# A change to a kernel

A Trainium2 kernel in raw Bass. Each change is traced through the code before it is run; then its result is given, and at the end why.

## The inputs

From the reference program:

~~~python
D_MODEL = 1024
BATCH = 1
SEQ = 256
DEPTH = 2
N_EVEN = (DEPTH + 1) // 2
N_ODD = DEPTH // 2
DEEPNORM_ALPHA = (2 * DEPTH) ** 0.25
DEEPNORM_BETA = (8 * DEPTH) ** -0.25
LN_EPS = 1e-5
RMS_EPS = 1e-6
SWA_HEADS = 8
SWA_KV_HEADS = 2
SWA_HEAD_DIM = 64
SWA_WINDOW = 128
SWA_BLOCK = 128
ROPE_DIM = SWA_HEAD_DIM // 4
ROPE_THETA = 500000.0
DN_HEADS = 4
DN_HEAD_DIM = 128
DN_CONV = 4
DN_CHUNK = 64
DN_QKV = 3 * DN_HEADS * DN_HEAD_DIM
EVEN_SPLITS = (SWA_HEADS * SWA_HEAD_DIM, SWA_KV_HEADS * SWA_HEAD_DIM, SWA_KV_HEADS * SWA_HEAD_DIM,
               DN_HEADS * DN_HEAD_DIM, DN_HEADS * DN_HEAD_DIM, DN_HEADS * DN_HEAD_DIM,
               DN_HEADS * DN_HEAD_DIM, DN_HEADS, DN_HEADS)
EVEN_PROJ = sum(EVEN_SPLITS)
MIX_WIDTH = SWA_HEADS * SWA_HEAD_DIM + DN_HEADS * DN_HEAD_DIM
SSM_D_INNER = 2 * D_MODEL
SSM_HEAD_DIM = 64
SSM_HEADS = SSM_D_INNER // SSM_HEAD_DIM
SSM_GROUPS = 4
SSM_STATE = 128
SSM_CONV = 4
SSM_CHUNK = 128
FFN_DIM = 2816
N_EXPERTS = 8
~~~

The reference program's inputs, by name, type and shape:

~~~text
x: float32 [1, 256, 1024]
ln_g: float32 [2, 2, 1024]
ln_b: float32 [2, 2, 1024]
even_w_in: float32 [1, 1024, 2824]
swa_sinks: float32 [1, 8]
dn_conv_w: float32 [1, 4, 1536]
dn_a_log: float32 [1, 4]
dn_dt_bias: float32 [1, 4]
dn_norm_w: float32 [1, 128]
even_w_out: float32 [1, 1024, 1024]
ssm_w_in: float32 [1, 1024, 5152]
ssm_conv_w: float32 [1, 4, 3072]
ssm_conv_b: float32 [1, 3072]
ssm_dt_bias: float32 [1, 32]
ssm_a_log: float32 [1, 32]
ssm_d: float32 [1, 32]
ssm_norm_w: float32 [1, 2048]
ssm_w_out: float32 [1, 2048, 1024]
ffn_w_gate: float32 [1, 1024, 2816]
ffn_w_up: float32 [1, 1024, 2816]
ffn_w_down: float32 [1, 2816, 1024]
moe_w_router: float32 [1, 1024, 8]
moe_b_router: float32 [1, 8]
moe_w_gate: float32 [1, 8, 1024, 3584]
moe_w_up: float32 [1, 8, 1024, 3584]
moe_w_down: float32 [1, 8, 3584, 1024]
~~~

## The kernel

This version passes the check below. Parts that the changes do not touch are left out, as marked.

~~~python
from contextlib import ExitStack
import numpy as np
import concourse.bass as bass
from concourse import mybir
ALU = mybir.AluOpType
ACT = mybir.ActivationFunctionType
F32 = mybir.dt.float32
BF16 = mybir.dt.bfloat16
F32R = mybir.dt.float32r
I32 = mybir.dt.int32
U32 = mybir.dt.uint32
AX = mybir.AxisListType.X
P = 128
SEQ = 256
TT = SEQ // P
D = 1024
KD = D // P
DEPTH = 2
ALPHA = (2 * DEPTH) ** 0.25
LN_EPS, RMS_EPS = 1e-5, 1e-6
# ... lines 21 to 32 left out
SI = 2048
SH, SD, SG, SN = 32, 64, 4, 128
NX = SI // P
NXBC = NX + 2 * SG
# ... lines 37 to 46 left out
RING = 4
PIECE = 2048
RAW = 7
CUT = 3
RAW_D = 6
# ... lines 52 to 68 left out
PROJ = []
# ... lines 70 to 72 left out
N2 = N1 + len(PROJ)
N_OUT = NX // 2
# ... lines 75 to 114 left out
def build(nc, dram, out, limit=99):
    with ExitStack() as ctx:
        def sb(name, shape, dt=F32):
            return ctx.enter_context(nc.sbuf_tensor(name, [P] + shape, dt))
        sems = {}
        def sem(name):
            if name not in sems:
                sems[name] = ctx.enter_context(nc.semaphore(name))
            return sems[name]
        ps = ctx.enter_context(nc.psum_tensor("ps", [P, 8, 512], F32))
# ... lines 125 to 128 left out
        ones = sb("ones", [P])
        x_tok = sb("x_tok", [TT, D])
# ... lines 131 to 150 left out
        nhalf = sb("nhalf", [TT])
        eps_rms = sb("eps_rms", [1])
# ... lines 153 to 155 left out
        raw = sb("raw", [RAW, PIECE])
        w_hi = sb("w_hi", [CUT, PIECE], F32R)
        w_lo = sb("w_lo", [CUT, PIECE], F32R)
# ... lines 159 to 166 left out
        with ExitStack() as late:
            y_hi = late.enter_context(nc.sbuf_tensor("y_hi", [P, NX, SEQ], F32R))
# ... lines 169 to 197 left out
        def ssm_nw(j):
            return pcol[:, P + CONV * NDN + j:P + CONV * NDN + j + 1]
# ... lines 200 to 209 left out
        CUT_END = RAW * PIECE + 2 * CUT * PIECE + 2 * KD * SEQ - RING * SLOT
        top = [0]
        def take(*shape, at=None):
            n = int(np.prod(shape))
            if at is not None:
                top[0] = at
            a = arena[:, top[0]:top[0] + n]
            top[0] += n
            assert top[0] <= 27200, top[0]
            if len(shape) == 2:
                a = a.rearrange("p (a b) -> p a b", b=shape[1])
            if len(shape) == 3:
                a = a.rearrange("p (a b c) -> p a b c", b=shape[1], c=shape[2])
            return a
# ... lines 224 to 250 left out
        qT = take(4, SEQ)
        s = take(AH, 384, at=0)
        kT = take(SEQ)
# ... lines 254 to 276 left out
        xdt = take(TT, SI, at=0)
        xdec = take(SI)
        Btok = take(SG * SN)
        state = take(SI)
        seg = take(2, 8, P)
        MT = take(2, 8, P)
        cb = take(8, P)
        xbcT = take(NXBC, SEQ, at=CUT_END)
# ... lines 285 to 292 stand in the diff
            return (xT_hi, xT_lo)[k.start // KD][:, k.start % KD:k.start % KD + k.stop - k.start, :]
        sz = take(TT, SH)
        sdt = take(TT, SH)
        saz = take(TT, SH)
        se2 = take(TT, SH)
        dA = take(TT, SH)
        sea = take(SH)
# ... lines 300 to 305 stand in the diff
            return ap.unsqueeze(1).to_broadcast([P, n, ap.shape[1]])
        def slot(i):
            return ring[:, i * SLOT:(i + 1) * SLOT]
        w_in0, w_out0 = dram["even_w_in"][0], dram["even_w_out"][0]
        w_in1, w_out1 = dram["ssm_w_in"][0], dram["ssm_w_out"][0]
        def cols(w, a, n):
            return w.rearrange("(k p) n -> p k n", p=P)[:, :, a:a + n]
        def rows(w, a, n):
            return w.rearrange("(k p) n -> p k n", p=P)[:, a:a + n, :]
        pieces0 = {n: cols(w_in0, B0 + 2 * P * q, 2 * P) for q, n in enumerate(N_DN)}
        for n, at, width in ((N_GATE, G0, 512), (N_Q, Q0, 512), (N_KV, K0, 256)):
# ... lines 317 to 323 stand in the diff
        d_lo_made = sem("dense_lo_made")
        d_piece_used = sem("dense_piece_used")
        def piece_size(n):
            return PIECE // 2 if isinstance(n, int) and N_KV <= n < N0 else PIECE
        def raw_before(i):
            return 16 * len(range(i, NPRE, RAW_D)) if i < RAW_D else 0
        block = ctx.enter_context(nc.Block())
        @block.sync
        def _(sp):
            sp.dma_start(x_tok[:, 0, :], dram["x"][0, 0:P, :]).then_inc(sem("x_loaded"), 16)
# ... lines 334 to 337 left out
            def unit(src, i):
                fill(slot(i)[:, :].rearrange("p (k n) -> p k n", n=D), src, loaded[i])
            wg, wu, wd = dram["ffn_w_gate"][0], dram["ffn_w_up"][0], dram["ffn_w_down"][0]
            def piece(n, i, src):
                sp.wait_ge(d_lo_made, n + 1)
                k, width = src.shape[1], src.shape[2]
                sp.dma_start(raw[:, i, 0:k * width].rearrange("p (k n) -> p k n", k=k), src).then_inc(raw_loaded[i], 16)
# ... lines 345 to 348 left out
            sp.sem_inc(d_lo_made, RAW_D)
            for n in range(N0):
                piece(n, n % RAW_D, pieces0[n])
                if n == RAW_D - 1:
# ... lines 353 to 355 left out
            sp.wait_ge(d_lo_made, RAW_D + N0)
            unit(*out_units[0])
            sp.wait_ge(d_piece_used, CUT + N0)
            unit(*out_units[1])
            if limit < 2:
# ... lines 361 to 371 left out
            piece(N1 - 1, (N1 - 1) % RAW_D, d_piece(FSTEPS - 1))
            if limit < 3:
# ... lines 374 to 383 left out
            for i in range(RAW):
                if i < RAW_D:
                    sp.wait_ge(d_lo_made, RAW_D + (NPRE - 1 - (NPRE - 1 - i) % RAW_D) + 1)
                sp.sem_inc(lo_made, 1)
            def load_piece(e, it, n, j, what, half):
# ... lines 389 to 394 left out
                sp.dma_start(raw[:, i, :].rearrange("p (k n) -> p k n", k=src.shape[1]), src).then_inc(raw_loaded[i], 16)
# ... lines 396 to 423 left out
            more = sp.value_load(over[0:1, 0:1].bitcast(I32), min_val=0, max_val=SEQ)
# ... lines 425 to 432 left out
        def _(pool):
            pool.memset(ones[:, :], 1.0).then_inc(sem("pool_set"), 1)
            pool.memset(zerob[:, :], 0.0).then_inc(sem("pool_set"), 1)
            pool.memset(nhalf[:, :], -0.5).then_inc(sem("pool_set"), 1)
# ... lines 437 to 446 left out
            small(prow_b[CONV * NDN:CONV * NDN + NX, :], dram["ssm_norm_w"][0].rearrange("(j p) -> j p", p=P))
            small(prow_b[CONV * NDN + NX:CONV * NDN + NX + NXBC, :], dram["ssm_conv_b"][0].rearrange("(j p) -> j p", p=P))
            small(prow_a[0:CONV * NXBC, :], dram["ssm_conv_w"][0].rearrange("k (j p) -> (k j) p", p=P))
# ... lines 450 to 456 left out
            pool.wait_ge(d_lo_made, RAW_D + CUT)
            small(w_dt[:, :, :], cols(w_in1, SI + NXBC * P, SH), "params_loaded")
# ... lines 459 to 463 left out
            def join(n):
                pool.wait_ge(sem("xT_lo_made"), 4 * (n + 1))
                pool.tensor_tensor(xT[:, :, :], xT_hi[:, :, :].bitcast(F32), xT_lo[:, :, :].bitcast(F32), ALU.add
                                   ).then_inc(sem("xT_joined"), 1)
            join(0)
            for n in range(2 * DEPTH):
                if n >= limit:
                    break
# ... lines 472 to 479 stand in the diff
            act.dma_start(x_tok[:, 1, :], dram["x"][0, P:2 * P, :]).then_inc(sem("x_loaded"), 16)
            def load_ln(n):
                act.wait_ge(sem("ln_done"), TT * n)
                act.dma_start(ln_gb[:, 0], dram["ln_g"][n // 2][n % 2].partition_broadcast(P)).then_inc(sem("ln_loaded"), 16)
                act.dma_start(ln_gb[:, 1], dram["ln_b"][n // 2][n % 2].partition_broadcast(P)).then_inc(sem("ln_loaded"), 16)
            def turn_high(n):
                for b in range(4):
                    t, q = b // 2, b % 2
                    act.wait_ge(sem("x_turned"), 4 * n + b + 1)
                    act.copy(xT_hi[:, 4 * q:4 * q + 4, t * P:(t + 1) * P], ps[:, b, :].rearrange("p (k t) -> p k t", k=4)
                             ).then_inc(sem("xT_hi_made"), 1)
            def dense_high(n, i, c, rounds):
                act.wait_ge(raw_loaded[i], 16 * rounds)
                act.wait_ge(d_piece_used, n + 1)
                size = piece_size(n)
                act.copy(w_hi[:, c, 0:size], raw[:, i, 0:size]).then_inc(sem("dense_hi_made"), 1)
            def turn_copies(n, quarters):
                for b in quarters:
                    t, q = b // 2, b % 2
                    act.wait_ge(sem("x_turned"), 4 * n + b + 1)
                    act.copy(xT[:, 4 * q:4 * q + 4, t * P:(t + 1) * P], ps[:, b, :].rearrange("p (k t) -> p k t", k=4)
                             ).then_inc(sem("xT_copied"), 1)
            act_step = [0]
            def link(ins):
                act_step[0] += 1
                ins.then_inc(sem("act_step"), 1)
                act.wait_ge(sem("act_step"), act_step[0])
            turn_high(0)
            for n in range(CUT):
                dense_high(n, n, n, 1)
            for m in range(N0):
                n = m + CUT
                if n < N0:
                    dense_high(n, n % RAW_D, n % CUT, n // RAW_D + 1)
# ... lines 514 to 517 left out
                if m == N_GATE + 1:
                    act.wait_ge(d_piece_used, CUT + m + 1)
# ... lines 520 to 522 left out
            act.activation(eadn[:, :], dn_al[:, :], ACT.Exp).then_inc(sem("dn_eb"), 1)
            act.wait_ge(sem("dn_z"), 1)
            act.activation(adn[:, :, :], adn[:, :, :], ACT.Exp, scale=-1.0).then_inc(sem("dn_e1"), 1)
            act.activation(ebdn[:, :, :], ba[:, :, 0:DH], ACT.Exp, scale=-1.0).then_inc(sem("dn_eb"), 1)
            act.wait_ge(sem("dn_e1"), 1)
            act.activation(e2dn[:, :, :], adn[:, :, :], ACT.Ln, bias=1.0).then_inc(sem("dn_e2"), 1)
            for b in range(4):
                act.wait_ge(sem("dn_ss"), b + 1)
                act.activation(rn[:, 512 * b:512 * b + 512], ps[:, b, :], ACT.Ln, bias=eps_rms[:, 0:1]).then_inc(sem("norm_ln"), 1)
            for b in range(4):
                act.wait_ge(sem("norm_ln"), b + 1)
                act.activation(rn[:, 512 * b:512 * b + 512], rn[:, 512 * b:512 * b + 512], ACT.Exp, scale=-0.5).then_inc(sem("dn_rn"), 1)
            act.wait_ge(sem("dn_cols"), 1)
            act.activation(dke[:, :], ddk[:, :], ACT.Exp).then_inc(sem("dn_dke"), 1)
            act.activation(egc1[:, :], ngc[:, 1, :], ACT.Exp, scale=-1.0).then_inc(sem("dn_dke"), 1)
# ... lines 538 to 542 left out
            def exponentials(n):
# ... lines 544 to 548 left out
                if n == 1:
                    act.activation(sdx[:, :, :], sdx[:, :, :], ACT.Exp).then_inc(sem("att_exp"), 1)
            def copy_p(b):
                act.wait_ge(sem("p_turned"), b + 1)
                act.copy(pT[:, 4 * b:4 * b + 4, :], ps[:, 7, :].rearrange("p (k t) -> p k t", k=4)).then_inc(sem("pT_copied_act"), 1)
            def copy_mix(b):
                act.wait_ge(sem("att_out"), b + 1)
                act.copy(mixT[:, 2 * b:2 * b + 2, :], ps[:, 6 + b, :].rearrange("p (k t) -> p k t", k=2)).then_inc(sem("mix_att"), 1)
# ... lines 557 to 572 left out
            for lv in range(1, LEVELS):
                for t in range(TT):
                    act.wait_ge(sem("inv_P"), 2 * lv + t + 1)
                    act.copy(Pm[:, t * DH:(t + 1) * DH, :], ps[:, t, :].rearrange("p (h c) -> p h c", h=DH)).then_inc(sem("inv_P_copied"), 1)
# ... lines 577 to 579 left out
            act.copy(wT[:, :, :], ps[:, 2, :].rearrange("p (h c) -> p h c", h=DH)).then_inc(sem("dn_w_copied"), 1)
            act.wait_ge(sem("dn_S"), 1)
            act.copy(S1[:, :, :], ps[:, 4, :].rearrange("p (h c) -> p h c", h=DH)).then_inc(sem("dn_S_copied"), 1)
            act.wait_ge(sem("dn_oss"), 1)
            link(act.activation(orn[:, :], oss[:, :], ACT.Ln, bias=eps_rms[:, 0:1], scale=1.0 / DD))
            act.activation(orn[:, :], orn[:, :], ACT.Exp, scale=-0.5).then_inc(sem("dn_orn"), 1)
            act.wait_ge(sem("o_turned"), 2)
            act.copy(mixT[:, 4:8, P:2 * P], ps[:, 1, :].rearrange("p (h c) -> p h c", h=DH)).then_inc(sem("mix_dn"), 1)
# ... lines 588 to 592 left out
            for n in range(N0, N0 + CUT):
                dense_high(n, n % RAW_D, n % CUT, n // RAW_D + 1)
            load_ln(1)
            turn_high(1)
            def ffn_silu(b, step):
                act.wait_ge(d_piece_used, 3 * step + (CUT + N0 + 2))
                act.activation(sg[:, b, :], ps[:, 2 * b, :], ACT.Silu).then_inc(sem("ffn_silu"), 1)
            with act.Fori(0, FSTEPS // 2) as i:
                dense_high(6 * i + (N0 + 3), 3, 0, i + (N0 // RAW_D + 1))
                ffn_silu(0, 2 * i)
                dense_high(6 * i + (N0 + 4), 4, 1, i + (N0 // RAW_D + 1))
                dense_high(6 * i + (N0 + 5), 5, 2, i + (N0 // RAW_D + 1))
                dense_high(6 * i + (N0 + 6), 0, 0, i + (N0 // RAW_D + 2))
                ffn_silu(1, 2 * i + 1)
                dense_high(6 * i + (N0 + 7), 1, 1, i + (N0 // RAW_D + 2))
                dense_high(6 * i + (N0 + 8), 2, 2, i + (N0 // RAW_D + 2))
            ffn_silu(0, FSTEPS - 1)
            if limit < 3:
# ... lines 611 to 613 left out
            for n in range(N1, N1 + CUT):
                dense_high(n, n % RAW_D, n % CUT, n // RAW_D + 1)
            load_ln(2)
            turn_high(2)
            for m, (kind, q) in enumerate(PROJ):
                n = N1 + m + CUT
                if n < N2:
                    dense_high(n, n % RAW_D, n % CUT, n // RAW_D + 1)
                if kind == 0:
                    act.wait_ge(sem("ssm_conv"), q + 1)
                    for j in (2 * q, 2 * q + 1):
                        act.activation(xbcT[:, j, :], xbcT[:, j, :], ACT.Silu, bias=ssm_cb(j)).then_inc(sem("ssm_silu"), 1)
                else:
                    act.wait_ge(d_piece_used, CUT + N1 + m + 1)
                    act.activation(zT[:, 2 * q:2 * q + 2, :], ps[:, 4 + q % 4, :].rearrange("p (k t) -> p k t", k=2), ACT.Silu
                                   ).then_inc(sem("z_silu"), 1)
            act.wait_ge(sem("ssm_z"), 1)
            link(act.activation(saz[:, :, :], saz[:, :, :], ACT.Exp, scale=-1.0))
            act.activation(se2[:, :, :], saz[:, :, :], ACT.Ln, bias=1.0).then_inc(sem("ssm_sp"), 1)
            act.wait_ge(sem("params_loaded"), 16 * 6)
            act.activation(sea[:, :], ssm_al[:, :], ACT.Exp).then_inc(sem("ssm_sp"), 1)
            act.wait_ge(sem("B_turned"), 1)
            act.copy(Btok[:, :], ps[:, 0, :]).then_inc(sem("B_copied"), 1)
            act.wait_ge(sem("ssm_cols"), 1)
            act.activation(sdec[:, :], sdd[:, :], ACT.Exp).then_inc(sem("ssm_dec"), 1)
            for t in range(TT):
                act.wait_ge(sem("cb_made"), t + 1)
                act.copy(cb[:, 4 * t:4 * t + 4, :], ps[:, 2 + t, :].rearrange("p (g c) -> p g c", g=SG)).then_inc(sem("cb_copied"), 1)
# ... lines 642 to 647 stand in the diff
                if i >= 2:
                    act.wait_ge(sem("MT_made"), i - 1)
                for r in range(8):
# ... lines 651 to 678 stand in the diff
                act.wait_ge(piece_used, count(PPE, it, (n + 1)))
                act.copy(e_hi((n + 2 * odd) % CUT_E), raw[:, i, :]).then_inc(sem("hi_made"), 1)
            if limit >= 5:
                act.wait_ge(d_piece_used, CUT + NPRE)
                cut_high(0, (0, 0), 0)
            turn_copies(3, (0, 1))
            if limit >= 5:
# ... lines 686 to 689 left out
            if limit < 5:
# ... lines 691 to 693 left out
            act.activation(g1[:, :, :], dm[:, :, :], ACT.Exp).then_inc(sem("rt_e"), 1)
            def gathered_high(it):
                for q in range(2):
                    act.wait_ge(sem("xg_made"), count(2, it, (q + 1 + FIRST)))
                    act.copy(xg_hi[:, 4 * q:4 * q + 4, :], ps[:, 2 + q, :].rearrange("p (k t) -> p k t", k=4)
# ... lines 699 to 703 left out
            def turned(it, j):
                act.wait_ge(sem("eh_turned"), count(ESTEPS, it, (j + 1)))
                act.copy(ehT_hi[:, j % 2], ps[:, 4, :].rearrange("p (k t) -> p k t", k=4)).then_inc(sem("ehT_hi_made"), 1)
            def copy_G(it):
                act.wait_ge(sem("G_turned"), count(1, it, (1 + FIRST)))
                act.copy(G[:, :, :], ps[:, 7, 0:TT * P].rearrange("p (t c) -> p t c", t=TT)).then_inc(sem("G_copied"), 1)
            def output_high(it, n):
                act.wait_ge(piece_used, count(PPE, it, (CUT_E + n + 1)))
                act.wait_ge(sem("e_scattered"), count(4, it, FIRST))
                for h in range(2):
                    act.copy(oe_hi[:, h, :], ps[:, 5 + h, :]).then_inc(sem("oe_hi_made"), 1)
# ... lines 715 to 759 left out
            more = act.value_load(over[0:1, 0:1].bitcast(I32), min_val=0, max_val=SEQ)
# ... lines 761 to 775 left out
        def _(dve):
            step = [0]
            def link(ins):
                step[0] += 1
                ins.then_inc(sem("dve_step"), 1)
                dve.wait_ge(sem("dve_step"), step[0])
            TTO, TS, STT = dve.tensor_tensor, dve.tensor_scalar, dve.scalar_tensor_tensor
            def four(ap):
                return ap.rearrange("p (k t) -> p k t", k=4)
            def turn_copies(n):
                dve.wait_ge(sem("x_turned"), 4 * n + 4)
                dve.tensor_copy(xT[:, 4:8, P:2 * P], four(ps[:, 3, :])).then_inc(sem("xT_copied"), 1)
            def turn_low(n):
                for b in range(4):
                    t, q = b // 2, b % 2
                    ks = slice(4 * q, 4 * q + 4)
                    dve.wait_ge(sem("xT_hi_made"), 4 * n + b + 1)
                    TTO(xT_lo[:, ks, t * P:(t + 1) * P], four(ps[:, b, :]), xT_hi[:, ks, t * P:(t + 1) * P].bitcast(F32),
                        ALU.subtract).then_inc(sem("xT_lo_made"), 1)
            def dense_low(n, i, c):
                dve.wait_ge(sem("dense_hi_made"), n + 1)
                size = piece_size(n)
                TTO(w_lo[:, c, 0:size], raw[:, i, 0:size], w_hi[:, c, 0:size].bitcast(F32), ALU.subtract).then_inc(d_lo_made, 1)
            def layer_norm(n, ready, x=x_tok, add=True):
                dve.wait_ge(sem("ln_loaded"), 32 * (n + 1) + 16)
# ... lines 801 to 807 stand in the diff
                    link(dve.bn_stats(stats[:, t, 1, :], xt[:, 512:1024]))
                    link(dve.bn_aggr(mv[:, t, :], stats[:, t, :, :].rearrange("p b s -> p (b s)")))
                    TS(mv[:, t, 1:2], mv[:, t, 1:2], LN_EPS, None, ALU.add).then_inc(sem("ln_var"), 1)
                    link(STT(xt, xt, mv[:, t, 0:1], ln_gb[:, 0, :], ALU.subtract, ALU.mult))
                    dve.wait_ge(sem("ln_rstd"), TT * n + t + 1)
                    STT(xt, xt, rstd[:, t:t + 1], ln_gb[:, 1, :], ALU.mult, ALU.add).then_inc(sem("ln_done"), 1)
            def conv(chunks, src, dst, tap):
                for j in chunks:
                    last = TS(dst(j), src(j), tap(CONV - 1, j), None, ALU.mult)
                link(last)
                for k in range(1, CONV):
                    for j in chunks:
                        last = STT(dst(j)[:, k:SEQ], src(j)[:, 0:SEQ - k], tap(CONV - 1 - k, j), dst(j)[:, k:SEQ], ALU.mult, ALU.add)
# ... lines 821 to 823 left out
            link(dve.memset(eps_rms[:, :], RMS_EPS))
            turn_low(0)
            for n in range(CUT):
                dense_low(n, n, n)
            dve.wait_ge(sem("params_turned"), 1)
            dve.wait_ge(sem("taps_loaded"), 16 * 11)
            dve.tensor_copy(pcol[:, 0:CONV * NXBC], ps[:, 7, 0:CONV * NXBC])
            dve.tensor_copy(pcol[:, P:P + 88], ps[:, 7, P:P + 88]).then_inc(sem("params_copied"), 1)
            dve.wait_ge(sem("params_copied"), 1)
            for m in range(N0):
                n = m + CUT
                if n < N0:
                    dense_low(n, n % RAW_D, n % CUT)
                if m in N_DN:
                    q = N_DN.index(m)
                    dve.wait_ge(d_piece_used, CUT + m + 1)
                    conv((2 * q, 2 * q + 1), lambda j: ps[:, (j // 2) % 4, (j % 2) * SEQ:(j % 2 + 1) * SEQ],
# ... lines 841 to 852 left out
            link(TTO(zdn[:, :, :], ba[:, :, DH:2 * DH], over_heads(dn_dtb[:, :], TT), ALU.add))
            STT(adn[:, :, :], zdn[:, :, :], -1.0, zdn[:, :, :], ALU.mult, ALU.max).then_inc(sem("dn_z"), 1)
            rn3 = rn[:, :].rearrange("p (k t) -> p k t", t=SEQ)
            dve.wait_ge(sem("dn_rn"), 2)
            STT(dnT[:, 0:4, :], dnT[:, 0:4, :], DD ** -0.5, rn3[:, 0:4, :], ALU.mult, ALU.mult).then_inc(sem("dn_qk"), 1)
# ... lines 858 to 872 left out
            TTO(x2, r4[2], r4[3], ALU.add).then_inc(sem("rope_done"), 1)
# ... lines 874 to 881 left out
            TTO(ddk[:, :], ps[:, 4, 8:12], ngc[:, 0, :], ALU.add).then_inc(sem("dn_cols"), 1)
# ... lines 883 to 909 left out
            def copy_qk(n):
# ... lines 911 to 913 left out
                else:
                    dve.tensor_copy(kT[:, :], ps[:, 6, 0:SEQ]).then_inc(sem("qT_copied"), 1)
# ... lines 916 to 925 left out
            def maximum():
# ... lines 927 to 931 left out
                TTO(sdx[:, :, :], nmx[:, :, :], over_heads(sinks[:, :], 2), ALU.add).then_inc(sem("att_max"), 1)
# ... lines 933 to 969 left out
            for lv in range(LEVELS):
# ... lines 971 to 975 left out
                for t in range(TT):
                    hs = slice(t * DH, (t + 1) * DH)
                    if lv == 0:
# ... lines 979 to 981 left out
                        TTO(X[:, hs, :], over_heads(ident, DH), four(ps[:, t, :]), ALU.subtract).then_inc(sem("inv_X"), 1)
# ... lines 983 to 996 left out
            TTO(vnew[:, :, :], u[:, 4:8, :], four(ps[:, 5, :]), ALU.subtract).then_inc(sem("dn_vnew"), 1)
# ... lines 998 to 1002 left out
            dve.tensor_reduce(oss[:, :], osq[:, :, :], AX, ALU.add).then_inc(sem("dn_oss"), 1)
# ... lines 1004 to 1017 left out
            def ffn_h(b, step):
                dve.wait_ge(sem("ffn_silu"), step + 1)
                dve.wait_ge(d_piece_used, 3 * step + (CUT + N0 + 2))
# ... lines 1021 to 1028 left out
            with dve.Fori(0, FSTEPS // 2) as i:
                dense_low(6 * i + (N0 + 3), 3, 0)
                ffn_h(0, 2 * i)
                dense_low(6 * i + (N0 + 4), 4, 1)
                dense_low(6 * i + (N0 + 5), 5, 2)
                dense_low(6 * i + (N0 + 6), 0, 0)
                ffn_h(1, 2 * i + 1)
                dense_low(6 * i + (N0 + 7), 1, 1)
                dense_low(6 * i + (N0 + 8), 2, 2)
            ffn_h(0, FSTEPS - 1)
            if limit >= 3:
                for n in range(N1, N1 + 2):
                    dense_low(n, n % RAW_D, n % CUT)
            layer_norm(1, [(sem("ffn_tile"), 1), (d_piece_used, CUT + N1)])
            if limit < 3:
# ... lines 1044 to 1046 left out
            dense_low(n, n % RAW_D, n % CUT)
            for m, (kind, q) in enumerate(PROJ):
                if m == DT_AT + 1:
# ... lines 1050 to 1053 left out
                    link(TTO(sz[:, :, :], ps[:, 7, 0:TT * SH].rearrange("p (t h) -> p t h", t=TT), over_heads(ssm_dtb[:, :], TT), ALU.add))
                    STT(saz[:, :, :], sz[:, :, :], -1.0, sz[:, :, :], ALU.mult, ALU.max).then_inc(sem("ssm_z"), 1)
                n = N1 + m + CUT
                if n < N2:
                    dense_low(n, n % RAW_D, n % CUT)
                if kind == 0:
                    dve.wait_ge(d_piece_used, CUT + N1 + m + 1)
                    conv((2 * q, 2 * q + 1), lambda j: ps[:, (j // 2) % 4, (j % 2) * SEQ:(j % 2 + 1) * SEQ],
                         lambda j: xbcT[:, j, :], ssm_tap).then_inc(sem("ssm_conv"), 1)
            dve.wait_ge(sem("ssm_sp"), 2)
            link(STT(sdt[:, :, :], sz[:, :, :], 0.0, se2[:, :, :], ALU.max, ALU.add))
            STT(dA[:, :, :], sdt[:, :, :], -1.0, over_heads(sea[:, :], TT), ALU.mult, ALU.mult).then_inc(sem("dA_made"), 1)
# ... lines 1066 to 1072 left out
            link(TS(nacs[:, :, :], ps[:, 1, 0:TT * SH].rearrange("p (t h) -> p t h", t=TT), -1.0, None, ALU.mult))
            TTO(sdd[:, :], ps[:, 1, 64:96], nacs[:, 0, :], ALU.add).then_inc(sem("ssm_cols"), 1)
            dve.wait_ge(sem("ssm_dec"), 1)
            TTO(xdec[:, :].rearrange("p (h d) -> p h d", d=SD), xdt[:, 0, :].rearrange("p (h d) -> p h d", d=SD),
                bc(sdec[:, :], SD), ALU.mult).then_inc(sem("xdec_made"), 1)
            def y_diag(i):
                t, g = i // SG, i % SG
                dve.wait_ge(sem("y_made"), i + 1)
                for c in range(4):
                    j = 4 * g + c
# ... lines 1083 to 1089 stand in the diff
                    dve.wait_ge(sem("y_made"), i - 1)
                TTO(MT[:, i % 2], seg[:, i % 2], over_heads(cb[:, i, :], 8), ALU.mult).then_inc(sem("MT_made"), 1)
                if i:
# ... lines 1093 to 1126 stand in the diff
                dve.wait_ge(sem("hi_made"), count(PPE, it, (n + 1)))
                TTO(e_lo(c), raw[:, n % RAW, :], e_hi(c).bitcast(F32), ALU.subtract).then_inc(lo_made, 1)
            if limit >= 5:
                cut_low(0, (0, 0), 0)
            turn_copies(3)
            if limit < 5:
                return
            def select_rows(e, it, places):
                dve.wait_ge(sem("xg_made"), count(2, it, FIRST))
                dve.wait_ge(sem("G_turned"), count(1, it, FIRST))
                for t in range(TT):
                    ins = TS(sel_rows[:, t, :], iota, places[:, t, bass.ds(e, 1)], None, ALU.is_equal)
# ... lines 1139 to 1141 left out
            link(TTO(lg[:, :, :], ps[:, 4, 0:TT * E].rearrange("p (t e) -> p t e", t=TT), over_heads(brt[:, :], TT), ALU.add))
# ... lines 1143 to 1145 left out
            TTO(dm[:, :, :], top8[:, :, 1:2], top8[:, :, 0:1], ALU.subtract).then_inc(sem("rt_dm"), 1)
            link(dve.tensor_copy(idxf[:, :, :], idx8[:, :, 0:2].bitcast(U32)))
            for t in range(TT):
                TS(oh1[:, t, :], iota8, idxf[:, t, 0:1], None, ALU.is_equal)
                link(TS(oh2[:, t, :], iota8, idxf[:, t, 1:2], None, ALU.is_equal))
            TTO(sel[:, :, :], oh1[:, :, :], oh2[:, :, :], ALU.add).then_inc(sem("sel_made"), 1)
            dve.wait_ge(sem("ranks"), 1)
            ps_rank = ps[:, 4, 32:32 + TT * E].rearrange("p (t e) -> p t e", t=TT)
            link(STT(rank[:, :, :], ps_rank, 1.0, sel[:, :, :], ALU.add, ALU.mult))
            link(TS(rank[:, :, :], rank[:, :, :], -1.0, None, ALU.add))
            select_rows(0, (0, 0), rank)
            dve.wait_ge(sem("rt_e"), 1)
            link(TS(g2[:, :, :], g1[:, :, :], 1.0, None, ALU.add))
            link(dve.reciprocal(g2[:, :, :], g2[:, :, :]))
            link(TTO(g1[:, :, :], g1[:, :, :], g2[:, :, :], ALU.mult))
            for t in range(TT):
                link(TS(comb[:, t, :], oh1[:, t, :], g2[:, t, :], None, ALU.mult))
                link(STT(comb[:, t, :], oh2[:, t, :], g1[:, t, :], comb[:, t, :], ALU.mult, ALU.add))
            cut_low(2, (0, 0), 0)
            link(TS(rank2[:, :, :], rank[:, :, :], -float(P), None, ALU.add))
            link(dve.tensor_reduce(cnt[:, :], ps[:, 4, 64:64 + E], AX, ALU.max))
            link(TS(cnt[:, :], cnt[:, :], -float(P), 0.0, ALU.add, ALU.max))
            dve.tensor_copy(over[:, :].bitcast(I32), cnt[:, :]).then_inc(sem("overflow_known"), 1)
            for t in range(TT):
                last = TS(yacc[:, t, :], x_tok[:, t, :], ALPHA, None, ALU.mult)
            last.then_inc(sem("yacc_open"), 1)
            def gathered_low(it):
                for q in range(2):
                    dve.wait_ge(sem("xg_hi_made"), count(2, it, (q + 1)))
                    hs = slice(4 * q, 4 * q + 4)
                    TTO(xg_lo[:, hs, :], four(ps[:, 2 + q, :]), xg_hi[:, hs, :].bitcast(F32), ALU.subtract).then_inc(sem("xg_lo_made"), 1)
# ... lines 1177 to 1180 left out
            def turned(it, j):
                dve.wait_ge(sem("ehT_hi_made"), count(ESTEPS, it, (j + 1)))
                TTO(ehT_lo[:, j % 2], four(ps[:, 4, :]), ehT_hi[:, j % 2].bitcast(F32), ALU.subtract).then_inc(sem("ehT_made"), 1)
            def output_low(it, h):
                dve.wait_ge(sem("oe_hi_made"), count(2, it, (h + 1)))
                TTO(oe_lo[:, h, :], ps[:, 5 + h, :], oe_hi[:, h, :].bitcast(F32), ALU.subtract).then_inc(sem("oe_lo_made"), 1)
            def add(e, it, q, bank):
                dve.wait_ge(sem("e_added"), count(4, it, FIRST))
                dve.wait_ge(sem("e_scattered"), count(4, it, (q + 1) + FIRST))
                yq = yacc[:, q // 2, 512 * (q % 2):512 * (q % 2) + 512]
                STT(yq, ps[:, bank, :], comb[:, q // 2, bass.ds(e, 1)], yq, ALU.mult, ALU.add).then_inc(sem("e_added"), 1)
# ... lines 1192 to 1260 left out
            layer_norm(3, [(sem("e_added"), 4 * E + FIRST)] * TT, x=yacc, add=False)
        @block.tensor
        def _(pe):
            mm = pe.matmul
            def turn_tile(n, t):
                if n:
                    pe.wait_ge(sem("ln_done"), TT * (n - 1) + t + 1)
                for q in range(2):
# ... lines 1269 to 1271 left out
                    last.then_inc(sem("x_turned"), 1)
# ... lines 1273 to 1279 left out
            def output_part(i, t):
                slot_ = out_units[i][1]
                pe.wait_ge(loaded[slot_], 32)
# ... lines 1283 to 1289 left out
            def three_wx(out_ap, c, k, cs, first, last_):
                whi, wlo = [w[:, c, :].rearrange("p (k n) -> p k n", k=KD)[:, k, cs] for w in (w_hi, w_lo)]
# ... lines 1292 to 1294 left out
            def columns(n, c, bank):
                pe.wait_ge(d_lo_made, n + (RAW_D + 1))
# ... lines 1297 to 1299 left out
                last.then_inc(d_piece_used, 1)
            def halves(n, width, place):
                for half in range(2):
                    c = (n + half) % CUT
                    pe.wait_ge(d_lo_made, RAW_D + n + half + 1)
                    whi, wlo = [w[:, c, 0:4 * width].rearrange("p (k n) -> p k n", k=4) for w in (w_hi, w_lo)]
                    for t in range(TT):
                        ts_ = slice(t * P, (t + 1) * P)
# ... lines 1308 to 1312 left out
                    last.then_inc(d_piece_used, 1)
            pe.wait_ge(sem("x_loaded"), 48)
            turn(0)
            pe.sem_inc(d_piece_used, CUT)
# ... lines 1317 to 1337 left out
            for b in range(4):
                pe.wait_ge(sem("dn_sq"), b + 1)
                mm(ps[:, b, :], ones[:, :], sq[:, 512 * b:512 * b + 512], start=True, stop=True).then_inc(sem("dn_ss"), 1)
            def kk_products(t):
                ts_ = slice(t * P, (t + 1) * P)
# ... lines 1343 to 1353 left out
            mm(ps[:, 4, 8:12], ones[:, :], gdn[:, 0, :], start=True, stop=True).then_inc(sem("dn_gc"), 1)
# ... lines 1355 to 1516 left out
            def ffn_down(n, c, step, close):
                pe.wait_ge(d_lo_made, n + (RAW_D + 1))
                pe.wait_ge(sem("ffn_h"), step + (1 + FIRST))
                whi, wlo = [w[:, c, :].rearrange("p (k n) -> p k n", k=2) for w in (w_hi, w_lo)]
                for t in range(TT):
                    ts_ = slice(t * P, (t + 1) * P)
                    for h in range(2):
                        cs = slice(512 * h, 512 * h + 512)
                        for k in range(2):
                            out_ap = ps[:, 4 + 2 * t + h, :]
# ... lines 1527 to 1531 left out
                last.then_inc(d_piece_used, 1)
# ... lines 1533 to 1548 left out
            for m, (kind, q) in enumerate(PROJ):
# ... lines 1550 to 1560 left out
                if kind == 1 and q >= 4:
                    pe.wait_ge(sem("z_silu"), q - 3)
                columns(n, n % CUT, (0 if kind == 0 else 4) + q % 4)
            pe.wait_ge(sem("ssm_silu"), NXBC)
            for t in range(TT):
                for q in range(4):
                    if t == 1 and q == 0:
                        pe.wait_ge(sem("z_silu"), NX // 2)
# ... lines 1569 to 1575 left out
            mm(ps[:, 1, 64:96], ones[:, :], dA[:, 0, :], start=True, stop=True).then_inc(sem("acs_made"), 1)
# ... lines 1577 to 1579 left out
            for t in range(TT):
                for g in range(SG):
                    last = mm(ps[:, 2 + t, g * P:(g + 1) * P], xbcT[:, NX + g, t * P:(t + 1) * P],
                              xbcT[:, NX + SG + g, t * P:(t + 1) * P], start=True, stop=True)
# ... lines 1584 to 1587 left out
            for g in range(SG):
                mm(ps[:, 4 + g, :], Btok[:, g * P:(g + 1) * P], xdec[:, 512 * g:512 * g + 512], start=True, stop=True
                   ).then_inc(sem("state_made"), 1)
            def acs_rows(i):
                t, g = i // SG, i % SG
# ... lines 1593 to 1599 left out
                for b in range(2):
                    bank = ps[:, 2 * (i % 2) + b, :]
                    mm(bank, identb[:, :], over_heads(maskb[:, :], 4), start=True, stop=False)
                    for r in range(4):
                        h = 8 * g + 4 * b + r
                        last = mm(bank[:, r * P:(r + 1) * P], dA[:, t, h:h + 1].to_broadcast([P, P]), tri, start=False, stop=r == 3)
                last.then_inc(sem("acs_rows"), 1)
            def y_products(i):
                t, g = i // SG, i % SG
                pe.wait_ge(sem("MT_made"), i + 1)
                if i == 0:
                    pe.wait_ge(sem("state_copied"), SG)
                if i >= 2:
                    pe.wait_ge(sem("y_added"), i - 1)
# ... lines 1614 to 1619 left out
            for i in range(TT * SG):
                if i + 1 < TT * SG:
                    acs_rows(i + 1)
                y_products(i)
            pe.wait_ge(sem("seg_made"), 8 * TT * SG)
            for q in range(4):
                b = 2 * (q % 2)
                if q >= 2:
                    pe.wait_ge(sem("yoff_added"), q - 1)
                for c in range(4):
                    j = 4 * q + c
                    mm(ps[:, b, c * P:(c + 1) * P], state[:, j * P:(j + 1) * P], xbcT[:, NX + SG + q, P:2 * P], start=True, stop=True)
                    for r in range(2):
# ... lines 1633 to 1668 stand in the diff
                turn_tile(3, t)
                if limit < 5:
                    continue
                pe.wait_ge(sem("xT_copied"), 2 * t + 2)
                token_major(ps[:, 4, t * E:(t + 1) * E], w_rt, t).then_inc(sem("logits"), 1)
            if limit < 5:
                return
# ... lines 1676 to 1678 left out
            mm(ps[:, 4, 40:40 + E], ones[:, :], sel[:, 0, :], start=False, stop=True)
            mm(ps[:, 4, 64:64 + E], ones[:, :], sel[:, 0, :], start=True, stop=False)
            mm(ps[:, 4, 64:64 + E], ones[:, :], sel[:, 1, :], start=False, stop=True).then_inc(sem("ranks"), 1)
            def gather(it):
                pe.wait_ge(sem("sel_rows_made"), count(1, it, 1))
                for q in range(2):
                    for k in range(4):
                        c = 4 * q + k
                        for t in range(TT):
                            last = mm(ps[:, 2 + q, k * P:(k + 1) * P], x_tok[:, t, c * P:(c + 1) * P], sel_rows[:, t, :],
                                      start=t == 0, stop=t == TT - 1)
                    last.then_inc(sem("xg_made"), 1)
            def three(out_ap, hi, lo, whi, wlo, start, stop):
                mm(out_ap, hi, whi, start=start, stop=False)
                mm(out_ap, hi, wlo, start=False, stop=False)
                return mm(out_ap, lo, whi, start=False, stop=stop)
            def pieces(n, odd, k):
                return [w((n + 2 * odd) % CUT_E).rearrange("p (k n) -> p k n", k=k) for w in (e_hi, e_lo)]
            def product(it, odd, j, what, n):
                if what == 0:
                    pe.wait_ge(sem("e_h"), count(ESTEPS, it, (j - 1 if 0 < j < ESTEPS else j) + FIRST))
                for half in range(PPU):
                    pe.wait_ge(lo_made, count(PPE, it, (RAW + n + half + 1)))
                    whi, wlo = pieces(n + half, odd, 4)
                    for kk in range(4):
                        k = 4 * half + kk
                        last = three(ps[:, 2 * side(j) + what, :], xg_hi[:, k, :], xg_lo[:, k, :], whi[:, kk, :], wlo[:, kk, :],
# ... lines 1706 to 1713 left out
            def down(it, odd, j, n):
# ... lines 1715 to 1717 left out
                for half in range(PPU):
                    pe.wait_ge(lo_made, count(PPE, it, (RAW + n + half + 1)))
                    whi, wlo = pieces(n + half, odd, 2)
                    for cc in range(2):
                        c = 2 * half + cc
                        for h in range(2):
                            cs = slice(512 * h, 512 * h + 512)
# ... lines 1725 to 1821 left out
~~~

## The check

Each version is built for the chip and then run in the instruction-level simulator with its race detector on. The run must end, and the outputs must be finite and agree with the reference within bounds. A version can fail by a data race, a semaphore race, a deadlock, NaN or inf, wrong values, a read of memory that it has not written, or a refusal by the build. The simulator fills memory that was never written with NaN and refuses most reads of bytes that still belong to an earlier tile.

## Change 1, to the kernel above

~~~diff
--- before.py
+++ after.py
@@ -285,8 +285,8 @@
         zT = take(NX, SEQ)
         er = take(2, 512)
         yo = take(2, 512)
-        ysq = xbcT[:, NX:NXBC, :].rearrange("p (a b) t -> p a (b t)", a=2)
-        yrn = er.rearrange("p a b -> p (a b)").rearrange("p (g t) -> p g t", g=SG)
+        ysq = [raw[:, RAW - 1, 0:1024], raw[:, RAW - 1, 1024:2048]] + [
+            xbcT[:, NX + SG * i:NX + SG * i + SG, :].rearrange("p k t -> p (k t)") for i in range(2)]
         def y_lo(k):
             if isinstance(k, int):
                 return (xT_hi, xT_lo)[k // KD][:, k % KD, :]
@@ -300,6 +300,12 @@
         nacs = take(TT, SH)
         sdd = take(SH)
         sdec = take(SH)
+        ymean = take(TT * SG)
+        yrn = take(TT * SG)
+        def y_bank(g):
+            return 4 - 4 * (g % 2)
+        def out_c(n):
+            return (n - N2) % CUT
         def bc(ap, n):
             return ap.unsqueeze(2).to_broadcast([P, ap.shape[1], n])
         def over_heads(ap, n):
@@ -317,7 +323,7 @@
             for half in range(2):
                 pieces0[n + half] = cols(w_in0, at, width)[:, 4 * half:4 * half + 4, :]
         out_units = [(rows(w_out0, 4 * i, 4), 2 + i) for i in range(2)]
-        loaded = [sem(f"slot{i}_loaded") for i in range(RING)]
+        loaded = {i: sem(f"slot{i}_loaded") for _, i in out_units}
         raw_loaded = [sem(f"raw{i}_loaded") for i in range(RAW)]
         lo_made = sem("lo_made")
         piece_used = sem("piece_used")
@@ -472,8 +478,10 @@
                 for t in range(TT):
                     pool.wait_ge(sem("ln_var"), TT * n + t + 1)
                     pool.tensor_tensor(rstd[:, t:t + 1], mv[:, t, 1:2], nhalf[:, t:t + 1], ALU.pow).then_inc(sem("ln_rstd"), 1)
-                if n == 1 and limit > 2:
+                if n == 1 and limit > 3:
                     join(2)
+                    pool.wait_ge(sem("y_mean"), 1)
+                    pool.tensor_tensor(yrn[:, :], ymean[:, :], nhalf[:, 0:1].to_broadcast([P, TT * SG]), ALU.pow).then_inc(sem("y_rn"), 1)
         @block.scalar
         def _(act):
             act.dma_start(const[:, 0:P], dram["shape_consts"][:, 0:P]).then_inc(sem("x_loaded"), 16)
@@ -642,6 +650,9 @@
             for g in range(SG):
                 act.wait_ge(sem("state_made"), g + 1)
                 act.copy(state[:, 512 * g:512 * g + 512], ps[:, 4 + g, :]).then_inc(sem("state_copied"), 1)
+            dense_high(N2, N2 % RAW_D, out_c(N2), N2 // RAW_D + 1)
+            act.wait_ge(sem("x_turned"), 4 * 3)
+            act.activation(x_tok[:, :, :], x_tok[:, :, :], ACT.Copy, scale=ALPHA)
             for i in range(TT * SG):
                 t, g = i // SG, i % SG
                 act.wait_ge(sem("acs_rows"), i + 1)
@@ -651,28 +662,33 @@
                     h = 8 * g + r
                     act.activation(seg[:, i % 2, r, :], ps[:, 2 * (i % 2) + r // 4, (r % 4) * P:(r % 4 + 1) * P], ACT.Exp,
                                    bias=nacs[:, t, h:h + 1]).then_inc(sem("seg_made"), 1)
-            for q in range(4):
+            def offset_decay(q):
                 act.wait_ge(sem("yoff_made"), q + 1)
                 if q >= 2:
                     act.wait_ge(sem("yoff_added"), q - 1)
                 act.activation(er[:, q % 2, :], ps[:, 1 + 2 * (q % 2), :], ACT.Exp).then_inc(sem("er_made"), 1)
-            dense_high(N2, N2 % RAW_D, N2 % CUT, N2 // RAW_D + 1)
-            act.wait_ge(sem("yoff_added"), 4)
+            def y_high(g):
+                act.wait_ge(sem("y_gated"), g + 1)
+                for j in range(4 * g, 4 * g + 4):
+                    last = act.activation(y_hi[:, j, :], xbcT[:, j, :], ACT.Copy, scale=ssm_nw(j))
+                last.then_inc(sem("y_hi_made"), 1)
+            def out_high(n):
+                dense_high(n, n % RAW_D, out_c(n), n // RAW_D + 1)
+            offset_decay(0)
+            offset_decay(1)
+            y_high(0)
+            offset_decay(2)
+            y_high(1)
+            out_high(N2 + 1)
+            offset_decay(3)
+            y_high(2)
+            y_high(3)
             for g in range(SG):
-                act.wait_ge(sem("y_ss"), g + 1)
-                act.activation(yrn[:, g, :], ps[:, 4 + g, 0:SEQ], ACT.Ln, bias=eps_rms[:, 0:1], scale=1.0 / (SI // SG)
-                               ).then_inc(sem("norm_ln"), 1)
-            for g in range(SG):
-                act.wait_ge(sem("norm_ln"), 4 + g + 1)
-                act.activation(yrn[:, g, :], yrn[:, g, :], ACT.Exp, scale=-0.5).then_inc(sem("y_rn"), 1)
-            for g in range(SG):
-                act.wait_ge(sem("y_full"), g + 1)
-                act.copy(y_hi[:, 4 * g:4 * g + 4, :], xbcT[:, 4 * g:4 * g + 4, :]).then_inc(sem("y_hi_made"), 1)
-                if g < CUT - 1:
-                    n = N2 + g + 1
-                    dense_high(n, n % RAW_D, n % CUT, n // RAW_D + 1)
+                act.activation(ysq[g], xbcT[:, 4 * g:4 * g + 4, :].rearrange("p k t -> p (k t)"), ACT.Square).then_inc(sem("ysq_made"), 1)
+                if g == 0:
+                    out_high(N2 + 2)
             for n in range(N2 + CUT, NPRE):
-                dense_high(n, n % RAW_D, n % CUT, n // RAW_D + 1)
+                out_high(n)
             def cut_high(n, it, odd):
                 i = n % RAW
                 act.wait_ge(raw_loaded[i], count(16 * (PPE // RAW), it, (16 * (n // RAW + 1) + raw_before(i))))
@@ -801,7 +817,9 @@
                 for t in range(TT):
                     xt = x[:, t, :]
                     dve.wait_ge(*ready[t])
-                    if add:
+                    if n == 2:
+                        link(group_add(SG - 1, t))
+                    elif add:
                         halves = xt.rearrange("p (b n) -> p b n", b=2)
                         link(STT(halves, halves, ALPHA, ps[:, 4 + 2 * t:6 + 2 * t, :], ALU.mult, ALU.add))
                     dve.bn_stats(stats[:, t, 0, :], xt[:, 0:512])
@@ -1083,7 +1101,17 @@
                     yj = xbcT[:, j, t * P:(t + 1) * P]
                     last = STT(yj, yj, dcol[:, j:j + 1], ps[:, 4 + i % 2, c * P:(c + 1) * P], ALU.mult, ALU.add)
                 last.then_inc(sem("y_added"), 1)
+                if t == 0:
+                    dve.wait_ge(sem("y_added"), i + 1)
+                    dve.wait_ge(sem("z_silu"), NX // 2)
+                    gated(g, 0)
+            def gated(g, t):
+                yg = xbcT[:, 4 * g:4 * g + 4, t * P:(t + 1) * P]
+                link(TTO(yg, yg, zT[:, 4 * g:4 * g + 4, t * P:(t + 1) * P], ALU.mult))
             for i in range(TT * SG):
+                if i == 2:
+                    dve.wait_ge(sem("state_made"), SG)
+                    dense_low(N2, N2 % RAW_D, out_c(N2))
                 dve.wait_ge(sem("seg_made"), 8 * (i + 1))
                 dve.wait_ge(sem("cb_copied"), TT)
                 if i >= 2:
@@ -1093,34 +1121,53 @@
                     y_diag(i - 1)
             y_diag(TT * SG - 1)
             dve.wait_ge(sem("y_added"), TT * SG)
-            for q in range(4):
+            def offset_add(q):
                 dve.wait_ge(sem("er_made"), q + 1)
                 link(TTO(yo[:, q % 2, :], er[:, q % 2, :], ps[:, 2 * (q % 2), :], ALU.mult))
                 yq = xbcT[:, 4 * q:4 * q + 4, P:2 * P]
                 TTO(yq, yq, four(yo[:, q % 2, :]), ALU.add).then_inc(sem("yoff_added"), 1)
-            dve.wait_ge(sem("yoff_added"), 4)
-            dve.wait_ge(sem("z_silu"), NX // 2)
-            for g in range(SG):
-                yg = xbcT[:, 4 * g:4 * g + 4, :]
-                link(TTO(yg, yg, zT[:, 4 * g:4 * g + 4, :], ALU.mult))
-                if g >= 2:
-                    dve.wait_ge(sem("y_ss"), g - 1)
-                TTO(ysq[:, g % 2, :].rearrange("p (k t) -> p k t", k=4), yg, yg, ALU.mult).then_inc(sem("ysq_made"), 1)
-            dense_low(N2, N2 % RAW_D, N2 % CUT)
-            for g in range(SG):
-                dve.wait_ge(sem("y_rn"), g + 1)
+                dve.wait_ge(sem("yoff_added"), q + 1)
+                yq = xbcT[:, 4 * q:4 * q + 4, P:2 * P]
+                TTO(yq, yq, zT[:, 4 * q:4 * q + 4, P:2 * P], ALU.mult).then_inc(sem("y_gated"), 1)
+            def y_low(g):
+                dve.wait_ge(sem("y_hi_made"), g + 1)
                 for j in range(4 * g, 4 * g + 4):
-                    last = STT(xbcT[:, j, :], xbcT[:, j, :], ssm_nw(j), yrn[:, g, :], ALU.mult, ALU.mult)
-                last.then_inc(sem("y_full"), 1)
-            for g in range(SG):
-                ks = slice(4 * g, 4 * g + 4)
-                dve.wait_ge(sem("y_hi_made"), g + 1)
-                TTO(y_lo(ks), xbcT[:, ks, :], y_hi[:, ks, :].bitcast(F32), ALU.subtract).then_inc(sem("y_ready"), 1)
-                if g < CUT - 1:
-                    n = N2 + g + 1
-                    dense_low(n, n % RAW_D, n % CUT)
+                    last = STT(y_lo(j), xbcT[:, j, :], ssm_nw(j), y_hi[:, j, :].bitcast(F32), ALU.mult, ALU.subtract)
+                last.then_inc(sem("y_ready"), 1)
+            def out_low(n):
+                dense_low(n, n % RAW_D, out_c(n))
+            def group_add(g, t):
+                xt = x_tok[:, t, :].rearrange("p (b n) -> p b n", b=2)
+                b = y_bank(g) + 2 * t
+                return STT(xt, ps[:, b:b + 2, :], yrn[:, SG * t + g:SG * t + g + 1], xt, ALU.mult, ALU.add)
+            offset_add(0)
+            offset_add(1)
+            y_low(0)
+            offset_add(2)
+            offset_add(3)
+            y_low(1)
+            out_low(N2 + 1)
+            y_low(2)
+            y_low(3)
+            out_low(N2 + 2)
+            dve.wait_ge(sem("y_ss"), 1)
+            TS(ymean[:, :], ps[:, 0, 0:TT * SG], 1.0 / (SI // SG), RMS_EPS, ALU.mult, ALU.add).then_inc(sem("y_mean"), 1)
             for n in range(N2 + CUT, NPRE):
-                dense_low(n, n % RAW_D, n % CUT)
+                out_low(n)
+                g = (n - N2 - CUT - 1) // 2
+                if n - N2 - CUT - 1 == 2 * g and g >= 0:
+                    if g == 0:
+                        dve.wait_ge(sem("y_rn"), 1)
+                    dve.wait_ge(d_piece_used, CUT + N2 + 2 * g + 2)
+                    for t in range(TT):
+                        last = group_add(g, t)
+                    last.then_inc(sem("y_summed"), 1)
+            dve.wait_ge(d_piece_used, CUT + N2 + 6)
+            dve.wait_ge(sem("y_summed"), 2)
+            for t in range(TT):
+                last = group_add(2, t)
+            last.then_inc(sem("y_summed"), 1)
+            dve.wait_ge(sem("y_summed"), 3)
             layer_norm(2, [(sem("out_tile"), 2), (d_piece_used, CUT + NPRE)])
             def cut_low(n, it, odd):
                 c = (n + 2 * odd) % CUT_E
@@ -1633,36 +1680,43 @@
                         last = mm(ps[64 * r:64 * r + 64, b + 1, c * P:(c + 1) * P], dA[:, 1, 2 * j + r:2 * j + r + 1].to_broadcast([P, SD]),
                                   tri, start=True, stop=True)
                 last.then_inc(sem("yoff_made"), 1)
-            for g in range(SG):
-                pe.wait_ge(sem("ysq_made"), g + 1)
-                if g == 0:
-                    pe.wait_ge(sem("y_added"), TT * SG)
-                for c in range(4):
-                    last = mm(ps[:, 4 + g, 0:SEQ], ones[:, :], ysq[:, g % 2, c * SEQ:(c + 1) * SEQ], start=c == 0, stop=c == 3)
-                last.then_inc(sem("y_ss"), 1)
-            pe.wait_ge(sem("y_rn"), SG)
             def y_out(i, t):
-                n = N2 + i
-                pe.wait_ge(sem("y_ready"), i // 2 + 1)
+                n, g = N2 + i, i // 2
+                pe.wait_ge(sem("y_ready"), g + 1)
                 pe.wait_ge(d_lo_made, RAW_D + n + 1)
-                whi, wlo = [w[:, n % CUT, :].rearrange("p (k n) -> p k n", k=2) for w in (w_hi, w_lo)]
+                whi, wlo = [w[:, out_c(n), :].rearrange("p (k n) -> p k n", k=2) for w in (w_hi, w_lo)]
                 ts_ = slice(t * P, (t + 1) * P)
                 for h in range(2):
                     cs = slice(512 * h, 512 * h + 512)
-                    out_ap = ps[:, 4 + 2 * t + h, :]
+                    out_ap = ps[:, y_bank(g) + 2 * t + h, :]
                     for kk in range(2):
                         k = 2 * i + kk
-                        mm(out_ap, y_hi[:, k, ts_], whi[:, kk, cs], start=k == 0, stop=False)
+                        mm(out_ap, y_hi[:, k, ts_], whi[:, kk, cs], start=k % 4 == 0, stop=False)
                         mm(out_ap, y_hi[:, k, ts_], wlo[:, kk, cs], start=False, stop=False)
-                        last = mm(out_ap, y_lo(k)[:, ts_], whi[:, kk, cs], start=False, stop=k == NX - 1)
+                        last = mm(out_ap, y_lo(k)[:, ts_], whi[:, kk, cs], start=False, stop=k % 4 == 3)
                 return last
-            for i in range(N_OUT - CUT):
-                y_out(i, 0)
-                y_out(i, 1).then_inc(d_piece_used, 1)
-            for i in range(N_OUT - CUT, N_OUT):
+            pe.wait_ge(sem("y_added"), TT * SG)
+            for g in range(SG):
+                if g == 1:
+                    pe.wait_ge(sem("yoff_added"), 4)
+                    pe.wait_ge(sem("ysq_made"), SG)
+                    for t in range(TT):
+                        for q in range(SG):
+                            for c in range(4):
+                                last = mm(ps[:, 0, SG * t + q:SG * t + q + 1], ysq[q][:, c * SEQ + t * P:c * SEQ + (t + 1) * P], ones[:, 0:1],
+                                          start=c == 0, stop=c == 3)
+                    last.then_inc(sem("y_ss"), 1)
+                    pe.wait_ge(sem("y_mean"), 1)
+                if g >= 2:
+                    pe.wait_ge(sem("y_summed"), g - 1)
+                if g < SG - 1:
+                    for i in (2 * g, 2 * g + 1):
+                        y_out(i, 0)
+                        y_out(i, 1).then_inc(d_piece_used, 1)
+            for i in (N_OUT - 2, N_OUT - 1):
                 last = y_out(i, 0)
             last.then_inc(sem("out_tile"), 1)
-            for i in range(N_OUT - CUT, N_OUT):
+            for i in (N_OUT - 2, N_OUT - 1):
                 y_out(i, 1).then_inc(d_piece_used, 1)
             pe.sem_inc(piece_used, CUT_E)
             for t in range(TT):
~~~

### Trace

1. Hunks in order.
- `ysq` becomes four 1024-wide pieces: two in `raw[:, 6]`, two over xbcT chunks 16 to 23. The old `yrn` over `er` goes.
- New `ymean` and `yrn` (8 columns each), `y_bank` and `out_c`.
- `loaded` becomes a dict over slots 2 and 3.
- Pool: `join(2)` under `limit > 3`, then a pow after `y_mean`, giving `y_rn`.
- ACT: early `dense_high(N2)`, x_tok scaled in place by ALPHA, `offset_decay`/`y_high`/`out_high`, and Square into ysq.
- DVE: `layer_norm` opens n=2 with `group_add(3, t)`; early gating; `dense_low(N2)` at i=2; `y_low`, `ymean`, and group sums into x_tok.
- PE: `y_out` per group, on banks 4-7 or 0-3, with the y_ss matmuls in bank 0.

2. Space. If SLOT is 4·D = 4096 (its definition is left out), CUT_END = 14336+12288+4096−16384 = 14336 elements. xbcT 6144, zT 4096, er 1024 and yo 1024 reach 26624; five 64s and sea reach 26976; nacs, sdd and sdec reach 27104; the 16 new elements reach 27120, that is 108480 bytes against 27200·4 = 108800. The assert holds.

3. Does anything else use `raw[:, 6]`? Dense pieces use `n % RAW_D`, slots 0 to 5. Expert loads follow SP's loop of `lo_made` increments, which first waits for the low cuts of the last six dense pieces. DVE issues those after `dve.wait_ge(sem("y_ss"), 1)`, so PE has finished with ysq. The xbcT part holds B and C; PE last reads C in the yoff products, and Square follows `offset_decay(3)`, which waits `yoff_made` 4. Both halves are safe.

4. Algebra. y_hi plus y_lo is y·nw. The y_ss matmul takes 128 channels by 128 tokens against `ones[:, 0:1]`, four chunks, so column SG·t+q holds the sum over 512 channels for each token partition. `yrn` then scales each output row. Each column closes before the next `start`, so clearing the bank's bits loses nothing. The sum ALPHA·x + Σ rn_g·out_g matches the old result.

5. Operands. Copy with a `[P,1]` scale is an ordinary ACTIVATE. `y_lo(j)` is written by STT into the F32R tiles xT_hi/xT_lo; their last PE readers finished before `z_silu` 8, which DVE waits for in `y_diag`. Pool reads only SBUF in its pow, so its lack of PSUM access is no obstacle.

6. Does `out_c` overwrite a live weight slot? ACT reaches `dense_high(N2)` after `state_made` 4, and TensorE matmuls complete in program order, so all PROJ matmuls are done. DVE waits `state_made` as well. PE reads with the same `out_c(n)`.

7. Deadlock, first trips. ACT runs `offset_decay(0)`, `offset_decay(1)`, `y_high(0)` (y_gated 1), `offset_decay(2)` (yoff_made 3, which needs yoff_added 1), `y_high(1)`, `out_high(N2+1)`, `offset_decay(3)`. DVE's `offset_add(3)` needs er_made 4, whose predecessors need only y_gated 2. DVE then cuts N2+1 and N2+2. PE's g=0 uses N2 and N2+1. At g=1 PE waits yoff_added 4 and ysq_made 4, posts y_ss, and DVE answers with y_mean. No cycle there.

8. Middle and last trips on DVE, n from N2+3 to N2+7. At N2+3, g = −1, so no sum. At N2+4, g=0: waits y_rn and d_piece_used CUT+N2+2, adds group 0, y_summed 1. At N2+6, g=1: waits d_piece_used CUT+N2+4, adds group 1, y_summed 2. N2+5 and N2+7 only cut. PE's g=2 needs y_summed 1, and g=3 needs y_summed 2. Piece N2+7 needs CUT+N2+5, reached by i=4 after y_summed 1. This drains.

9. PSUM banks. Groups 0 and 2 use 4-7, groups 1 and 3 use 0-3, and PE reuses a set only after y_summed for its last reader. Group 0 starts after `y_added` 8; the state copies in 4-7 ended before `y_products(0)`. Bank 0 goes to y_ss after yoff_added 4 and to group 1 after y_mean. `group_add(3, 0)` reads banks 0-1 while PE writes 2-3. No conflict.

10. Is the x_tok scaling ordered? ACT waits `x_turned` 12, so the turns have read it. Its result reaches DVE through later ACT increments such as y_hi_made (strict FIFO), PE and d_piece_used.

11. Are the group sums ordered among themselves? `STT(xt, ps[:, b:b + 2, :], yrn..., xt, ...)` reads and rewrites x_tok. `group_add(0, t)` posts y_summed 1; `group_add(1, t)` reads those bytes. In the loop the only sum waits are `y_rn`, for g=0, and `dve.wait_ge(d_piece_used, CUT + N2 + 2 * g + 2)`. Does d_piece_used CUT+N2+4 imply y_summed 1? PE's pieces 2 and 3 belong to g=1, and PE's wait stands under `if g >= 2`. They need only y_mean, y_ready 2 and low cuts up to N2+3, all issued before `group_add(0)`. Not implied.

12. Do the intervening cuts supply the order? `out_low(N2+5)` waits dense_hi_made N2+6, whose ACT copy needs d_piece_used CUT+N2+3. `out_low(N2+6)` needs CUT+N2+4. Raw loads depend on cuts six pieces older. None returns from an instruction issued after `group_add(0)`. DVE does not wait on its own d_lo_made.

13. Does queue order suffice? The Trainium skill says the Vector engine's drain does not make a same-engine read-after-write safe, and that a semaphore is needed; it also measured that one intervening DVE op removed the stale read, and two cuts stand here. Values may thus be right, yet no semaphore orders the pair. This code links such pairs throughout, and waits `y_summed` 2 before group 2 and 3 before the layer norm. The first pair alone has no such wait.

14. Ranking. Space, banks, algebra and progress close. What remains is the read-modify-write of x_tok from group 0 to group 1 on DVE, unordered on every schedule, which a race detector should report before values are compared. The doubt is whether the two intervening instructions count as ordering. The forecast is a data race on x_tok.

Verdict before the run: it fails with a data race (chance of passing: 22 in 100).

### Result

The version failed with a data race.

~~~text
RaceCondition: Single-core race (core 0)
READ(x_tok) without proper synchronization with prior op WRITE(x_tok) which is DVE instruction #491, but this READ is only synchronized with DVE instructions through #489.
Prior Instruction I-4534 : DVE TensorScalarPtr wait:S[dense_piece_used]>=70 out=[dt.float32@x_tok_set:[[2048, 128], [1, 1024]]] in=[dt.float32@ps_set+2048:[[4096, 128], [1, 1024]], dt.float32@arena_set+27112:[[27200, 128], [1, 1]], dt.float32@x_tok_set:[[2048, 128], [1, 1024]]] op0=AluOpType.mult reverse0=False op1=AluOpType.add reverse1=False apply_transpose=False is_tensor_scalar_addr=False is_scalar_tensor_tensor=True is_tensor_tensor_scan=False negate_second_output=False 
Current Instruction I-4541 : DVE TensorScalarPtr wait:S[dense_piece_used]>=72 out=[dt.float32@x_tok_set:[[2048, 128], [1, 1024]]] in=[dt.float32@ps_set:[[4096, 128], [1, 1024]], dt.float32@arena_set+27113:[[27200, 128], [1, 1]], dt.float32@x_tok_set:[[2048, 128], [1, 1024]]] op0=AluOpType.mult reverse0=False op1=AluOpType.add reverse1=False apply_transpose=False is_tensor_scalar_addr=False is_scalar_tensor_tensor=True is_tensor_tensor_scan=False negate_second_output=False 
~~~

## Trying a fix

Step 11 found it: I-4534 (waiting 70, `yrn` at 27112) is `group_add(0, 0)`, #491; I-4541 (waiting 72, 27113) is `group_add(1, 0)`, synchronized only through #489. Group 1 must wait for `y_summed` 1, as groups 2 and 3 wait for 2 and 3.

~~~diff
--- before.py
+++ after.py
@@ -1159,4 +1159,6 @@
                     if g == 0:
                         dve.wait_ge(sem("y_rn"), 1)
+                    else:
+                        dve.wait_ge(sem("y_summed"), g)
                     dve.wait_ge(d_piece_used, CUT + N2 + 2 * g + 2)
                     for t in range(TT):
~~~

In the loop g is 0 or 1, so the new wait is for `y_summed` 1, posted by the second `group_add(0, t)` on the same queue; it orders both tiles of x_tok before group 1 reads them. The increment is issued before the wait and needs nothing behind it, so no cycle appears, and no count or space changes. The remaining risk is a second fault in the early scaling, the reused banks or left-out lines that the race hid. Chance of passing: 86 in 100.

The patched version passed the check.

The run confirms the forecast: the race is gone and no second fault showed; the patched version was not run on a chip. The patch cures the fault. Group 1 now waits for group 0's sums, a dependency that the values already had, and every part of the change stays. Groups 2 and 3 already had their waits, so no other printed place needs mending.

## Why change 1 failed

The rule comes from the run: the checker does not take DVE issue order as ordering a read after a write; a wait must imply the earlier write, or an explicit drain must stand between. Before the change there was one read of the PSUM total into `x_tok` per tile, inside `layer_norm` and under `link`, so no two sums met.

On a chip (not run) harm is unlikely. The Trainium skill's Vector engine page reports that one intervening DVE op removed the measured stale read. Here `group_add(0, 1)` and two cuts intervene, though that page did not measure this instruction form.

The trace in hindsight. The trace's forecast was right. Steps 11 and 12 decided it: the waits before group 1 do not imply group 0's sum.

Step 3 is false at "DVE issues those after": the last six pieces are N2+2 to N2+7, and `out_low(N2 + 2)` precedes the `y_ss` wait. Five follow it. SP's waits still include N2+7, so raw slot 6 stays safe.

Step 14 is false at "the two intervening instructions": three stand between the named pair, `group_add(0, 1)` and two cuts.

Step 2 assumed the unseen SLOT; the printed offsets agree with it. The definition of `NPRE` is left out too: the patch's values of `g` and the last six pieces take it as `N2 + N_OUT`, which fits the pieces that PE's printed loops read. The result settles step 14's doubt: the intervening instructions did not count as ordering for the checker. The patched version passed, so the race hid no second fault that the check could find.

To carry over. When a change splits one sum into several read-modify-writes of the same SBUF tile on DVE, check every successive pair for a wait that implies the previous write, or an explicit drain between them. The same holds for any DVE read of bytes that an earlier DVE instruction wrote. A wait on another engine's progress serves only if that progress depends on the write.
